# A change to a kernel

A Trainium2 kernel in Tile for eight cores. Each change is traced through the code before it is run; then its result is given, and at the end why.

## The inputs

From the reference program:

~~~python
D_MODEL = 2048
BATCH = 1
SEQ = 512
DEPTH = 1
HG_HEADS = 8
HG_HEAD_DIM = 128
HG_WIDTH = HG_HEADS * HG_HEAD_DIM
ML_HEADS = 4
ML_QK_DIM = 128
ML_V_DIM = 256
ML_QK_WIDTH = ML_HEADS * ML_QK_DIM
ML_V_WIDTH = ML_HEADS * ML_V_DIM
ML_CONV = 4
CHUNK = 64
D_FF = 5632
FFN_CONV = 3
EPS = 1e-6
SPLIT_SIZES = (HG_WIDTH, HG_WIDTH, HG_WIDTH, HG_WIDTH, 2 * ML_QK_WIDTH, ML_V_WIDTH, ML_V_WIDTH, ML_HEADS, ML_HEADS, D_MODEL, D_MODEL)
IN_WIDTH = sum(SPLIT_SIZES)
FG_OFFSET = sum(SPLIT_SIZES[:8])
kernel_name = "hybrid_hgrn2_mlstm_convffn_block"
_drawn_inputs = setup_float32
def setup_float32(seed: int = 0) -> dict:
    key = jax.random.key(0)
    ks = jax.random.split(key, 24)
    f32 = jnp.float32
    def nrm(k, shape, scale):
        return jax.random.normal(k, shape, f32) * scale
    def gains(k, shape):
        return 1.0 + nrm(k, shape, 0.05)
    b_in = nrm(ks[6], (DEPTH, IN_WIDTH), 0.02)
    b_in = b_in.at[:, FG_OFFSET:FG_OFFSET + ML_HEADS].add(jnp.linspace(3.0, 6.0, ML_HEADS, dtype=f32))
    return {
        "x": nrm(ks[0], (BATCH, SEQ, D_MODEL), 1.0),
        "norm_mix_pre": gains(ks[1], (DEPTH, D_MODEL)),
        "norm_mix_post": gains(ks[2], (DEPTH, D_MODEL)),
        "norm_ffn_pre": gains(ks[3], (DEPTH, D_MODEL)),
        "norm_ffn_post": gains(ks[4], (DEPTH, D_MODEL)),
        "w_in": nrm(ks[5], (DEPTH, D_MODEL, IN_WIDTH), D_MODEL ** -0.5),
        "b_in": b_in,
        "hg_lb_logits": nrm(ks[7], (DEPTH + 1, HG_WIDTH), 0.1),
        "hg_norm": gains(ks[8], (DEPTH, HG_WIDTH)),
        "ml_conv_w": nrm(ks[9], (DEPTH, ML_CONV, 2 * ML_QK_WIDTH), ML_CONV ** -0.5),
        "ml_conv_b": nrm(ks[10], (DEPTH, 2 * ML_QK_WIDTH), 0.02),
        "ml_norm": gains(ks[11], (DEPTH, ML_V_WIDTH)),
        "w_up_a": nrm(ks[12], (DEPTH, HG_WIDTH, D_MODEL), HG_WIDTH ** -0.5),
        "w_up_b": nrm(ks[13], (DEPTH, ML_V_WIDTH, D_MODEL), ML_V_WIDTH ** -0.5),
        "w_out": nrm(ks[14], (DEPTH, D_MODEL, D_MODEL), D_MODEL ** -0.5),
        "ffn_w_gate": nrm(ks[15], (DEPTH, D_MODEL, D_FF), D_MODEL ** -0.5),
        "ffn_w_up": nrm(ks[16], (DEPTH, D_MODEL, D_FF), D_MODEL ** -0.5),
        "ffn_conv_w": nrm(ks[17], (DEPTH, FFN_CONV, D_FF), FFN_CONV ** -0.5),
        "ffn_conv_b": nrm(ks[18], (DEPTH, D_FF), 0.02),
        "ffn_w_down": nrm(ks[19], (DEPTH, D_FF, D_MODEL), D_FF ** -0.5),
    }
def setup_float32(seed=0):
    import zlib
    import numpy as np
    out = dict(_drawn_inputs(seed))
    spreads = {}
    factors = {'hg_lb_logits': 6.629, 'ml_conv_b': 6.63, 'ffn_conv_b': 4.901}
    for name, (base, spread) in spreads.items():
        noise = np.random.default_rng([zlib.crc32(name.encode()), seed]).standard_normal(out[name].shape)
        drawn = base * np.exp(spread * noise) if base else spread * noise
        out[name] = __import__('jax').numpy.asarray(drawn.astype(out[name].dtype))
    for name, factor in factors.items():
        out[name] = (out[name] * factor).astype(out[name].dtype)
    return out
def setup_inputs():
    return {k: jnp.asarray(v).astype(jnp.bfloat16) for k, v in setup_float32(0).items()}
~~~

## The kernel

This version passes the check below. Parts that the changes do not touch are left out, as marked.

~~~python
import numpy as np
from concourse import bass, mybir
BF = mybir.dt.bfloat16
F32 = mybir.dt.float32
ALU = mybir.AluOpType
ACT = mybir.ActivationFunctionType
AX = mybir.AxisListType
ALL = ("core_a", "core_b", "hbm")
EPS = 1e-6
D = 2048
T = 512
H = 256
K1 = 1024
def input_shard_spec():
    return {
        "norm_mix_post": (None, ALL),
        "norm_ffn_pre": (None, ALL),
        "norm_ffn_post": (None, ALL),
        "hg_lb_logits": (None, ALL),
        "hg_norm": (None, ALL),
        "ml_norm": (None, ALL),
        "w_up_a": (None, None, ALL),
# ... lines 23 to 30 left out
def _tables():
    i = np.arange(128)
    le = (i[:, None] <= i[None, :])
    maskbig = np.where(le, 0.0, 1e4)
    hgmask = (le & (i[:, None] // 64 == i[None, :] // 64)).astype(np.float64)
    sel = np.zeros((8, 16))
    for r in range(8):
        sel[r, 0:8] = (np.arange(8) // 2 == r // 2)
        sel[r, 8:12] = (np.arange(4) == r // 2)
        sel[r, 12:16] = (np.arange(4) == r // 2)
    big = np.concatenate([le.astype(np.float64), maskbig, hgmask], axis=1)
    return np.eye(128, dtype=np.float32), big.astype(np.float32), sel.astype(np.float32)
def kernel(tc, ins, outs):
    nc = tc.nc
    V, S, PE, G, SP = nc.vector, nc.scalar, nc.tensor, nc.gpsimd, nc.sync
# ... lines 46 to 49 left out
    sel_d = nc.inline_tensor(sel_np, name="tab_sel")
    x_d = ins["x"][0]
    win = ins["w_in"][0].rearrange("(k p) n -> p k n", p=128)
    bin_ = ins["b_in"][0]
    GROUPS = [list(range(8))]
    with (
        tc.sbuf_pool(name="P", bufs=1) as P,
        tc.sbuf_pool(name="C", bufs=1) as C,
        tc.psum_pool(name="ps", bufs=4) as PS,
        tc.manual_schedule(),
    ):
        def at(off_k, shape, dt, name):
            return P.tile(shape, dt, name=name, offset=int(off_k * K1))
        def region(lo, hi):
            pos = [lo * K1]
            def alloc(shape, dt, name):
                n = int(np.prod(shape[1:])) * (4 if dt == F32 else 2)
                t = P.tile(shape, dt, name=name, offset=int(pos[0]))
                pos[0] += -(-n // 32) * 32
                assert pos[0] <= hi * K1, name
                return t
            return alloc
        xt = [at(4 * j, [128, D], BF, f"x{j}") for j in range(4)]
        Wiv = at(16, [128, 16, 264], BF, "Wiv")
        Wqk = at(24.5, [128, 16, 128], BF, "Wqk")
        Wf = at(28.5, [128, 16, 128], BF, "Wf")
        Wq = at(32.5, [128, 16, 128], BF, "Wq")
        Wga = at(40, [128, 16, 256], BF, "Wga")
        Wog = at(48, [128, 16, 256], BF, "Wog")
        Wgb = at(56, [128, 16, 256], BF, "Wgb")
        hT = at(64, [128, 16, T], BF, "hT")
        qkrec = at(80, [128, 8, T], BF, "qkrec")
        Wfu = at(88.5, [128, 16, 640], BF, "Wfu")
        yrec = at(111, [128, 8, 2, T], BF, "yrec")
        Wua = at(127, [128, 8, 256], BF, "Wua")
        Wub = at(131, [128, 8, 256], BF, "Wub")
        mrec = at(135, [128, 8, 2, T], BF, "mrec")
        u_a = at(160, [128, 8, 2, H], BF, "u_a")
        junk = at(152, [128, D], BF, "junk")
        xo = at(156, [128, 4, 256], BF, "xo")
        sgf = at(152, [128, T], F32, "sgf")
        kk = at(154, [128, T], F32, "kk")
        expb = at(168, [128, T], F32, "expb")
        Mbc = at(170, [128, T], F32, "Mbc")
        Dt = at(172, [128, 4, 128], F32, "Dt")
        hn = at(174, [128, 4, 128], F32, "hn")
        bcum = at(170, [128, T], F32, "bcum")
        expn = at(158, [128, T], F32, "expn")
        RX = region(0, 16)
        RU = region(176, 190.6)
        RV = region(36.5, 40)
        ident_f = C.tile([128, 128], F32, name="ident_f")
        big = C.tile([128, 384], F32, name="big")
        tri, maskbig = big[:, 0:128], big[:, 128:256]
        ident = C.tile([128, 128], BF, name="ident")
        ones_bf = C.tile([128, 128], BF, name="ones_bf")
        hgmask = C.tile([128, 128], mybir.dt.uint16, name="hgmask")
        ones_f = C.tile([128, 128], F32, name="ones_f")
        mhalf = C.tile([128, 8], F32, name="mhalf")
        epsc = C.tile([128, 1], F32, name="epsc")
        sel = C.tile([128, 16], F32, name="sel")
        prow1 = C.tile([38, 128], BF, name="prow1")
        prowf = at(172, [4, 704], BF, "prowf")
        pf = C.tile([128, 80], F32, name="pf")
        bivb = C.tile([128, 520], BF, name="bivb")
        g3b = C.tile([128, 256], BF, name="g3b")
        ld = lambda dst, src: SP.dma_start(out=dst, in_=src)
        ld(xt[0][:], x_d[0:128, :])
        ld(xt[1][:], x_d[128:256, :])
        b1 = ins["b_in"][0:1, :]
        pid = SP.partition_id()
        head = pid // 2
        qkoff = (pid // 2) * 128 + (pid % 2) * 512
        paced = []
        def big_ld(dst, src, depth=2):
            i = SP.dma_start(out=dst, in_=src)
            if len(paced) >= depth:
                tc.add_manual_dep(i.ins, paced[-depth].ins.name,
                                  mybir.DependencyInfo(mybir.DependencyClass.Sync, mybir.DependencyReason.DATA))
            paced.append(i)
        wcol = lambda dst, off, n: big_ld(dst, win[:, :, bass.ds(off, n)])
        kview = lambda n, lo, hi: ins[n][0].rearrange("(k p) n -> p k n", p=128)[:, :, lo:hi]
        S.dma_start(out=ident_f[:], in_=id_d[:, :])
        S.dma_start(out=prow1[0:16, :], in_=ins["norm_mix_pre"][0].rearrange("(k p) -> k p", p=128))
        wcol(Wga[:], pid * 256 + 7176, 256)
        ld(xt[2][:], x_d[256:384, :])
        ld(xt[3][:], x_d[384:512, :])
        bg = bin_[7176:11272].rearrange("(m r p) -> m r p", m=2, p=128)
        for m in range(2):
            ld(prow1[22 + 2 * m:24 + 2 * m, :], bg[m, bass.ds(pid * 2, 2), :])
        ld(prow1[20:21, :], b1[:, bass.ds(qkoff + 4096, 128)])
        ld(prow1[21:22, :], ins["ml_conv_b"][0:1, bass.ds(qkoff, 128)])
        ld(prow1[26:30, :], ins["ml_conv_w"][0][:, bass.ds(qkoff, 128)])
        b4 = bin_[0:4096].rearrange("(m h p) -> m h p", m=4, p=128)
        ld(prow1[16:20, :], b4[:, bass.ds(pid, 1), :].rearrange("m o p -> m (o p)"))
        wcol(Wqk[:], qkoff + 4096, 128)
        ld(prow1[30:32, :], ins["hg_lb_logits"][:, :])
        ld(prow1[32:33, :], ins["hg_norm"][:, :])
        ld(prow1[33:34, :], ins["ml_norm"][:, :])
        ld(prow1[34:36, :], ins["norm_mix_post"][0].rearrange("(b p) -> b p", p=128))
        ld(prow1[36:38, :], ins["norm_ffn_pre"][0].rearrange("(b p) -> b p", p=128))
        wcol(Wf[:], pid * 128 + 1024, 128)
        ld(xo[:], x_d.rearrange("(j p) d -> p j d", p=128)[:, :, bass.ds(pid * 256, 256)])
        ld(prowf[0:3, :], ins["ffn_conv_w"][0])
        ld(prowf[3:4, :], ins["ffn_conv_b"][0:1, :])
        ld(bivb[:, 0:128], b1[:, bass.ds(pid * 128 + 2048, 128)].broadcast_to([128, 128]))
        wcol(Wiv[:, :, 0:128], pid * 128 + 2048, 128)
        ld(bivb[:, 128:256], b1[:, bass.ds(pid * 128 + 5120, 128)].broadcast_to([128, 128]))
        ld(bivb[:, 256:264], b1[:, 7168:7176].broadcast_to([128, 8]))
        ld(Wiv[:, :, 256:264], win[:, :, 7168:7176])
        wcol(Wiv[:, :, 128:256], pid * 128 + 5120, 128)
        wcol(Wq[:], pid * 128, 128)
        ld(sel[:], sel_d[bass.ds(pid, 1), :].broadcast_to([128, 16]))
        ld(big[:], big_d[:, :])
        wcol(Wog[:, :, 0:128], pid * 128 + 6144, 128)
        ld(bivb[:, 264:392], b1[:, bass.ds(pid * 128 + 6144, 128)].broadcast_to([128, 128]))
        ld(bivb[:, 392:520], b1[:, bass.ds(pid * 128 + 3072, 128)].broadcast_to([128, 128]))
        wcol(Wog[:, :, 128:256], pid * 128 + 3072, 128)
        ld(g3b[:], ins["norm_ffn_post"][0:1, :].broadcast_to([128, 256]))
        V.memset(ones_bf[:], 1.0)
        V.memset(ones_f[:], 1.0)
        V.memset(mhalf[:], -0.5)
        V.memset(epsc[:], EPS)
        V.tensor_copy(ident[:], ident_f[:])
        def rsq(dst, src, n, scale):
            V.tensor_scalar(dst, src, scale, EPS, ALU.mult, ALU.add)
            G.tensor_tensor(out=dst, in0=dst, in1=mhalf[:, 0:n], op=ALU.pow)
        nsem = [0]
        def send(cc, dst, src):
            sem = cc.sems[nsem[0]]
            nsem[0] += 1
            inc = cc.remote_dma_broadcast_einops(dst, src, remote_sem=sem, repeat="R p f -> S p R f")
            cc.wait_inc(sem, inc, acquire=[dst])
        hsl = [slice(0, H), slice(H, T)]
        ssr = [C.tile([128, 8, 2], F32, name=f"ssr{i}") for i in range(2)]
        strec = [C.tile([128, 8, 6], F32, name=f"strec{i}") for i in range(2)]
        hqb = C.tile([128, 1], F32, name="hqb")
        ssx = C.tile([128, 4], F32, name="ssx")
        sga = C.tile([128, 2, T], BF, name="sga")
        sgb = C.tile([128, 2, T], BF, name="sgb")
        xoT = C.tile([128, 2, T], BF, name="xoT")
        uu = [u_a, None]
        W1 = region(0, 16)
        def mm16(p, W, c0, n0, n1, k0=0, k1=16):
            for k in range(k0, k1):
                PE.matmul(p[:], W[:, k, c0:c0 + 128], hT[:, k, n0:n1], start=(k == 0), stop=(k == 15))
        def proj(W, c0, n0, n1, tag="mm"):
            p = PS.tile([128, n1 - n0], F32, name="pp", tag=tag)
            mm16(p, W, c0, n0, n1)
            return p
        def gate_half(W, dst, col, hh):
            for b in range(2):
                p = proj(W, b * 128, hh * H, (hh + 1) * H)
                S.activation(dst[:, b, hsl[hh]], p[:], ACT.Sigmoid, bias=pf[:, col + b:col + b + 1])
        qab = {}
        def up_part(hh, b):
            sl = hsl[hh]
            qa = PS.tile([128, H], F32, name="qa", tag="mm")
            for r in range(8):
                PE.matmul(qa[:], Wua[:, r, b * 128:(b + 1) * 128], yrec[:, r, 0, sl], start=(r == 0), stop=(r == 7))
            qb = PS.tile([128, H], F32, name="qb", tag="mm")
            for r in range(8):
                PE.matmul(qb[:], Wub[:, r, b * 128:(b + 1) * 128], yrec[:, r, 1, sl], start=(r == 0), stop=(r == 7))
            qab[hh, b] = qa, qb
        def up_merge(cc, hh, b):
            sl = hsl[hh]
            qa, qb = qab[hh, b]
            i = 2 * hh + b
            V.tensor_tensor(m1[b][:], qa[:], sga[:, b, sl], ALU.mult)
            V.tensor_tensor(m2[b][:], qb[:], sgb[:, b, sl], ALU.mult)
            V.tensor_tensor(mg[i][:], m1[b][:], m2[b][:], ALU.add)
            send(cc, mrec[:, :, b, sl], mg[i][:])
        def wout_half(cc, hh):
            sl = hsl[hh]
            for b in range(2):
                p = PS.tile([128, H], F32, name="pmo", tag="mm")
                for i in range(16):
                    bb, r = i // 8, i % 8
                    PE.matmul(p[:], Wout[:, 2 * r + bb, b * 128:(b + 1) * 128], mrec[:, r, bb, sl],
                              start=(i == 0), stop=(i == 15))
                g1c = pf[:, 34 + b:35 + b]
                S.activation(sqs[b][:, 0, :], p[:], ACT.Square)
                V.tensor_scalar(mo1[:, b, sl], p[:], g1c, None, ALU.mult)
                S.activation(sqs[b][:, 2, :], p[:], ACT.Square, scale=g1c)
                V.tensor_tensor(sqs[b][:, 1, :], mo1[:, b, sl], xoT[:, b, sl], ALU.mult)
        def wout_stats(cc, hh):
            pst = PS.tile([128, 6], F32, name="pst", tag="ra", bufs=2)
            for jj in range(2):
                for s in (0, 2, 1):
                    for b in range(2):
                        PE.matmul(pst[:, jj * 3 + s:jj * 3 + s + 1], sqs[b][:, s, jj * 128:(jj + 1) * 128],
                                  ones_bf[:, 0:1], start=(b == 0), stop=(b == 1))
            V.tensor_copy(stt[hh][:], pst[:])
            send(cc, strec[hh][:], stt[hh][:])
        def stats(hh):
            h2 = slice(2 * hh, 2 * hh + 2)
            V.tensor_reduce(st6[:], strec[hh][:].rearrange("p r s -> p s r"), AX.X, ALU.add)
            s3 = st6[:].rearrange("p (j s) -> p j s", s=3)
            rsq(r1[:, h2], s3[:, :, 0], 2, 1.0 / D)
            bcast(r1, r1b, hh)
            V.tensor_tensor(t2[:], s3[:, :, 2], r1[:, h2], ALU.mult)
            V.scalar_tensor_tensor(t2[:], s3[:, :, 1], 2.0, t2[:], ALU.mult, ALU.add)
            V.tensor_tensor(t2[:], t2[:], r1[:, h2], ALU.mult)
            V.tensor_tensor(t2[:], t2[:], ssx[:, h2], ALU.add)
            rsq(r2[:, h2], t2[:], 2, 1.0 / D)
        def bcast(rc, rb, hh):
            pb = PS.tile([128, 2, 128], F32, name="pb", tag="ra", bufs=2)
            for jj in range(2):
                PE.matmul(pb[:, jj, :], rc[:, 2 * hh + jj:2 * hh + jj + 1].broadcast_to([128, 128]), ident_f[:],
                          start=True, stop=True)
            S.copy(rb[:, hsl[hh]], pb[:].rearrange("p j t -> p (j t)"))
        def make_u(cc, hh):
            sl = hsl[hh]
            rb = r1b[:, sl].rearrange("p (o t) -> p o t", o=1).broadcast_to([128, 2, H])
            V.tensor_tensor(x2T[:, :, sl], mo1[:, :, sl], rb, ALU.mult)
            V.tensor_tensor(x2T[:, :, sl], x2T[:, :, sl], xoT[:, :, sl], ALU.add)
            for b in range(2):
                V.tensor_scalar(us[hh][:, b, :], x2T[:, b, sl], pf[:, 36 + b:37 + b], None, ALU.mult)
                send(cc, uu[hh][:, :, b, :], us[hh][:, b, :])
        with tc.collective(
            replica_groups=GROUPS,
            shared_outs=[qkrec[:], yrec[:], mrec[:], ssr[0][:], ssr[1][:], u_a[:], strec[0][:]],
            sems=15,
        ) as cc:
            warm = PS.tile([128, 128], F32, name="warm", tag="ro", bufs=2)
            for _ in range(44):
                PE.matmul(warm[:], ones_bf[:], ones_bf[:], start=True, stop=True)
            ssp = C.tile([128, 8], F32, name="ssp")
            rx = C.tile([128, 4], F32, name="rx")
            diag = [C.tile([128, 128], BF, name=f"diag{j}") for j in range(4)]
            XS = 1152
            cj = lambda t, j: t[:, j:j + 1]
            def xss(j):
                S.activation(junk[:, 0:XS], xt[j][:, 0:XS], ACT.Square, accum_out=cj(ssp, 2 * j))
                V.scalar_tensor_tensor(junk[:, XS:], xt[j][:, XS:], 1.0, xt[j][:, XS:], ALU.mult, ALU.mult,
                                       accum_out=cj(ssp, 2 * j + 1))
            def xrs(j):
                V.tensor_tensor(cj(ssx, j), cj(ssp, 2 * j), cj(ssp, 2 * j + 1), ALU.add)
                rsq(cj(rx, j), cj(ssx, j), 1, 1.0 / D)
            def xdiag(j):
                V.tensor_scalar(diag[j][:], ident[:], cj(rx, j), None, ALU.mult)
            def xtr(hh, k):
                pt = PS.tile([128, H], F32, name="pt", tag=("ra", "ro")[k % 2], bufs=2)
                for jj in range(2):
                    j = 2 * hh + jj
                    PE.matmul(pt[:, jj * 128:(jj + 1) * 128], xt[j][:, k * 128:(k + 1) * 128], diag[j][:],
                              start=True, stop=True)
                dst = hT[:, k, hsl[hh]]
                if k % 2 == 0:
                    S.activation(dst, pt[:], ACT.Copy, scale=pf[:, k:k + 1])
                else:
                    V.tensor_scalar(dst, pt[:], pf[:, k:k + 1], None, ALU.mult)
            xss(0)
            xrs(0)
            pfp = PS.tile([128, 72], BF, name="pfp", tag="ro", bufs=2)
            PE.transpose(pfp[:, 0:16], prow1[0:16, :], ident[0:16, 0:16])
            xss(1)
            xdiag(0)
            xrs(1)
            V.tensor_copy(pf[:, 0:16], pfp[:, 0:16])
            xdiag(1)
            pga = [PS.tile([128, H], F32, name="pga", tag="mm") for _ in range(2)]
            for k in range(19):
                if k < 16:
                    xtr(0, k)
                if k in (5, 9):
                    xss(2 if k == 5 else 3)
                if k in (7, 11):
                    xrs(2 if k == 7 else 3)
                if k in (10, 14):
                    xdiag(2 if k == 10 else 3)
                if k >= 3:
                    for b in range(2):
                        mm16(pga[b], Wga, b * 128, 0, H, k - 3, k - 2)
            pqk = PS.tile([128, T], F32, name="pqk", tag="mm")
            for k in range(17):
                if k < 16:
                    xtr(1, k)
                if k >= 1:
                    PE.matmul(pqk[:, 0:H], Wqk[:, k - 1, :], hT[:, k - 1, 0:H], start=(k == 1), stop=(k == 16))
            pfp2 = PS.tile([128, 72], BF, name="pfp2", tag="ro", bufs=2)
            PE.transpose(pfp2[:, 0:38], prow1[:], ident[0:38, 0:38])
            V.tensor_copy(pf[:, 16:38], pfp2[:, 16:38])
            for b in range(2):
                S.activation(sga[:, b, 0:H], pga[b][:], ACT.Sigmoid, bias=pf[:, 22 + b:23 + b])
            V.tensor_tensor(pf[:, 38:40], pf[:, 34:36], pf[:, 36:38], ALU.mult)
            V.tensor_scalar(hqb[:], pf[:, 16:17], 0.5, None, ALU.mult)
            uq = RX([128, 3 + T], BF, "uq")
            acq = RX([128, T], F32, "acq")
            sgc = RX([128, T], BF, "sgc")
            qk1 = RX([128, T], BF, "qk1")
            qkT = RX([128, 2, T], BF, "qkT")
            G.memset(uq[:, 0:3], 0.0)
            reset = RU([128, T], BF, "reset")
            at_sb = RU([128, 4, 128], BF, "at_sb")
            kz = RU([128, 4, 2, 128], BF, "kz")
            iv = RU([128, 4, 257], BF, "iv")
            qz = RX([128, 4, 2, 128], BF, "qz")
            G.memset(reset[:], 1.0)
            G.memset(reset[:].rearrange("p (n c) -> p n c", c=64)[:, :, 0:1], 0.0)
            G.memset(iv[:, :, 256:257], 1.0)
            G.memset(at_sb[:], 0.0)
            G.memset(kz[:], 0.0)
            G.memset(qz[:], 0.0)
            p = pqk
            for k in range(16):
                PE.matmul(pqk[:, H:], Wqk[:, k, :], hT[:, k, H:], start=(k == 0), stop=(k == 15))
            S.activation(uq[:, 3:], p[:], ACT.Identity, bias=pf[:, 20:21])
            V.tensor_scalar(acq[:], uq[:, 3:], pf[:, 29:30], pf[:, 21:22], ALU.mult, ALU.add)
            for j in range(3):
                V.scalar_tensor_tensor(acq[:], uq[:, j:j + T], pf[:, 26 + j:27 + j], acq[:], ALU.mult, ALU.add)
            S.activation(sgc[:], acq[:], ACT.Sigmoid)
            V.tensor_tensor(qk1[:], acq[:], sgc[:], ALU.mult)
            send(cc, qkrec[:], qk1[:])
            SP.dma_start(out=qkT[:], in_=qkrec[:, bass.ds(head * 2, 2), :])
            big_ld(Wgb[:], win[:, :, bass.ds(pid * 256 + 9224, 256)])
            big_ld(Wua[:], kview("w_up_a", 0, 256))
            big_ld(Wub[:], kview("w_up_b", 0, 256))
            qT, kT = qkT[:, 0, :], qkT[:, 1, :]
            lbc = C.tile([128, 3], F32, name="lbc")
            dl = C.tile([128, 1], F32, name="dl")
            V.tensor_tensor(dl[:], pf[:, 30:31], pf[:, 31:32], ALU.subtract)
            S.activation(lbc[:, 0:1], dl[:], ACT.Sigmoid)
            S.activation(lbc[:, 1:2], dl[:], ACT.Sigmoid, scale=-1.0)
            V.tensor_scalar(lbc[:, 2:3], lbc[:, 1:2], -1.0, None, ALU.mult)
            g8 = C.tile([128, 4, 8], F32, name="g8")
            gt = C.tile([128, 4, 2], F32, name="gt")
            thq = RX([128, T], BF, "thq")
            ki = RX([128, T], BF, "ki")
            ke = RX([128, 8, 64], BF, "ke")
            kef = ke[:].rearrange("p n c -> p (n c)")
            ebv = expb[:].rearrange("p (n c) -> p n c", c=64)
            piv = {}
            def iv_mm(j):
                piv[j] = p = PS.tile([128, 264], F32, name="piv", tag="mm")
                for k in range(16):
                    PE.matmul(p[:], hT[:, k, j * 128:(j + 1) * 128], Wiv[:, k, :], start=(k == 0), stop=(k == 15))
            def iv_evac(j):
                V.tensor_tensor(iv[:, j, 0:256], piv[j][:, 0:256], bivb[:, 0:256], ALU.add)
            def g8_evac(j):
                V.tensor_tensor(g8[:, j, :], piv[j][:, 256:264], bivb[:, 256:264], ALU.add)
# ... lines 391 to 394 left out
            V.tensor_tensor_scan(bcum[:], reset[:], sgf[:], 0.0, ALU.mult, ALU.add)
            S.activation(expn[:], bcum[:], ACT.Exp, scale=-1.0)
            S.activation(expb[:], bcum[:], ACT.Exp)
            iv_mm(0)
            pff = PS.tile([128, 24], BF, name="pff", tag="ro", bufs=2)
            for i in range(6):
                w = 128 if i < 5 else 64
                PE.transpose(pff[0:w, 4 * i:4 * i + 4], prowf[:, i * 128:i * 128 + w], ident[0:4, 0:4])
            g8_evac(0)
            iv_evac(0)
            V.tensor_copy(pf[:, 40:60], pff[:, 0:20])
            V.tensor_copy(pf[0:64, 60:64], pff[0:64, 20:24])
            iv_mm(1)
            V.tensor_tensor(ki[:], kk[:], expn[:], ALU.mult)
            V.tensor_tensor(ke[:], ki[:].rearrange("p (n c) -> p n c", c=64),
                            ebv[:, :, 63:64].broadcast_to([128, 8, 64]), ALU.mult)
            V.tensor_copy(hgmask[:], big[:, 256:384])
            g8_evac(1)
            iv_evac(1)
            g1 = C.tile([128, 4], F32, name="g1")
            lnw = C.tile([128, 1], F32, name="lnw")
            ebase = C.tile([128, 4], F32, name="ebase")
            V.memset(ebase[:], float(np.e))
            S.activation(lnw[:], ones_f[:, 0:1], ACT.Ln)
            for b in range(2):
                px = PS.tile([128, T], BF, name="px", tag="ra", bufs=2)
                for j in range(4):
                    PE.transpose(px[:, j * 128:(j + 1) * 128], xo[:, j, b * 128:(b + 1) * 128], ident[:])
                V.tensor_copy(xoT[:, b, :], px[:])
            iv_mm(2)
            g8_evac(2)
            iv_evac(2)
            pk = PS.tile([128, 4, 128], BF, name="pk", tag="ro", bufs=2)
            for i in range(4):
                PE.transpose(pk[:, i, :], kef[:, i * 128:(i + 1) * 128], ident[:])
            S.copy(kz[0:64, :, 0, :], pk[0:64])
            S.copy(kz[64:128, :, 1, :], pk[64:128])
            Wout = at(152, [128, 16, 256], BF, "Wout")
            for c in range(0, 16, 4):
                big_ld(Wout[:, c:c + 4, :], kview("w_out", 0, 256)[:, c:c + 4, :])
            for c in range(0, 16, 2):
                big_ld(Wfu[:, c:c + 2, :], kview("ffn_w_up", 0, 640)[:, c:c + 2, :])
            iv_mm(3)
            g8_evac(3)
            lf = C.tile([128, 4], F32, name="lf")
            Bc = C.tile([128, 4], F32, name="Bc")
            ac = C.tile([128, 4], F32, name="ac")
            em = C.tile([128, 4], F32, name="em")
            lnc = C.tile([128, 1], F32, name="lnc")
            V.memset(lnc[:], 0.5 * float(np.log(128.0)))
            V.tensor_tensor(g8[:], g8[:], sel[:, 8:16].rearrange("p (o h) -> p o h", o=1).broadcast_to([128, 4, 8]),
                            ALU.mult)
            V.tensor_reduce(gt[:], g8[:].rearrange("p j (g h) -> p j g h", h=4), AX.X, ALU.add)
# ... lines 448 to 452 left out
            pq = PS.tile([128, T], F32, name="pq", tag="mm")
            mm16(pq, Wq, 0, 0, T, 0, 4)
            pkv = [PS.tile([128, 4, 128], F32, name=f"pkv{i}", tag=("ro", "ra")[i], bufs=2) for i in range(2)]
            def kv_mm(n):
                PE.matmul(pkv[n // 4][:, n % 4, :], kz[:, n // 2, n % 2, :], iv[:, n // 2, 0:128], start=True, stop=True)
            Sb = RU([128, 7, 128], BF, "Sb")
            Sf = RU([128, 2, 128], F32, "Sf")
            def state(n):
                p = pkv[n // 4][:, n % 4, :]
                if n == 0:
                    V.tensor_copy(Sf[:, 1, :], p)
                else:
                    V.scalar_tensor_tensor(Sf[:, (n + 1) % 2, :], Sf[:, n % 2, :], ebv[:, n, 63:64], p,
                                           ALU.mult, ALU.add)
                G.tensor_copy(Sb[:, n, :], Sf[:, (n + 1) % 2, :])
            pog = []
            og_at = [0, 0]
            def og(n):
                for _ in range(n):
                    j, k = og_at
                    if j == 4:
                        return
                    if k == 0:
                        pog.append(PS.tile([128, 256], F32, name="pog", tag="mm"))
                    PE.matmul(pog[j][:], hT[:, k, j * 128:(j + 1) * 128], Wog[:, k, :], start=(k == 0), stop=(k == 15))
                    og_at[1] += 1
                    if og_at[1] == 16:
                        og_at[0], og_at[1] = j + 1, 0
            ogs = RU([128, 4, 256], BF, "ogs")
            th = P.tile([128, 4, 256], BF, name="th", offset=1056)
            def og_evac(j):
                V.tensor_tensor(ogs[:, j, :], pog[j][:], bivb[:, 264:520], ALU.add)
                S.activation(th[:, j, :], ogs[:, j, :], ACT.Tanh, scale=0.5)
            for n in range(7):
                kv_mm(n)
            mm16(pq, Wq, 0, 0, T, 4, 8)
            state(0)
            state(1)
            V.scalar_tensor_tensor(lf[:], fgv, 0.0, g1[:], ALU.min, ALU.subtract)
            pB = PS.tile([128, 4], F32, name="pB", tag="ro", bufs=2)
            PE.matmul(pB[:], tri, lf[:], start=True, stop=False, skip_group_check=True)
            for j in range(3):
                PE.matmul(pB[:, j + 1:4], ones_f[:], lf[:, 0:3 - j], start=False, stop=(j == 2), skip_group_check=True)
            for n in range(2, 4):
                state(n)
            V.tensor_tensor(ac[:], igv, pB[:], ALU.subtract)
            V.tensor_copy(Bc[:], pB[:])
            for n in range(4, 7):
                state(n)
            mm16(pq, Wq, 0, 0, T, 8, 12)
            pa = PS.tile([128, T], F32, name="pa", tag="ra", bufs=2)
            for j in range(4):
                PE.matmul(pa[:, j * 128:(j + 1) * 128], ac[:, j:j + 1].broadcast_to([128, 128]), ident_f[:],
                          start=True, stop=True)
            V.tensor_tensor_scan(Mbc[:], ones_f[:, 0:1].broadcast_to([128, T]), pa[:], 0.0, ALU.mult, ALU.max)
            mm16(pq, Wq, 0, 0, T, 12, 16)
            S.activation(thq[:], pq[:], ACT.Tanh, scale=0.5, bias=hqb[:])
            psT = PS.tile([128, 4, 128], F32, name="psT", tag="ro", bufs=2)
            for j in range(4):
                sl = slice(j * 128, (j + 1) * 128)
                PE.matmul(psT[:, j, :], kT[:, sl], qT[:, sl], start=True, stop=True)
            pk2 = PS.tile([128, 3, 128], BF, name="pk2", tag="ro", bufs=2)
            for j in range(3):
                PE.transpose(pk2[:, j, :], kT[:, j * 128:(j + 1) * 128], ident[:])
            ss4 = C.tile([128, 4], F32, name="ss4")
            jk = RX([128, 128], BF, "jk")
            po = {}
            def hg_out(hh):
                po[hh] = p = PS.tile([128, 2, 128], F32, name="po", tag="ra", bufs=2)
                for jj in range(2):
                    j = 2 * hh + jj
                    PE.matmul(p[:, jj, :], at_sb[:, j, :], iv[:, j, 0:128], start=True, stop=False)
                    if j:
                        PE.matmul(p[:, jj, :], qz[:, j, 0, :], Sb[:, 2 * j - 1, :], start=False, stop=False)
                    PE.matmul(p[:, jj, :], qz[:, j, 1, :], Sb[:, 2 * j, :], start=False, stop=True)
                for jj in range(2):
                    S.activation(jk[:], p[:, jj, :], ACT.Square, accum_out=ss4[:, 2 * hh + jj:2 * hh + jj + 1])
# ... lines 530 to 536 left out
            e5 = C.tile([128, 5], F32, name="e5")
            Mend = Mbc[:].rearrange("p (j t) -> p j t", t=128)[:, :, 127]
            def dts(hh):
                for j in (2 * hh, 2 * hh + 1):
                    Mj = Mbc[:, j * 128:(j + 1) * 128]
                    V.scalar_tensor_tensor(Dt[:, j, :], Mj, ac[:, j:j + 1], maskbig, ALU.subtract, ALU.max)
                S.activation(Db[:, 2 * hh:2 * hh + 2, :], Dt[:, 2 * hh:2 * hh + 2, :], ACT.Exp, scale=-1.0)
            def pms(hh):
                h2 = slice(2 * hh, 2 * hh + 2)
                V.tensor_tensor(Pm[:, h2, :], psT[:, h2, :], Db[:, h2, :], ALU.mult)
            def gbe(j):
                S.activation(gb[:, j, :], Mbc[:, 128 * j + 128:128 * j + 256], ACT.Exp, scale=-1.0,
                             bias=Mbc[:, 128 * j + 127:128 * j + 128])
# ... lines 550 to 564 left out
            pc = PS.tile([128, 3, 129], F32, name="pc", tag="mm")
            for j in range(3):
                PE.matmul(pc[:, j, :], kt2[:, j, :], iv[:, j, 128:257], start=True, stop=True)
            V.tensor_copy(Cf[:, 1, :], pc[:, 0, :])
            G.tensor_copy(Cb[:, 0, :], Cf[:, 1, :])
            pM = PS.tile([128, 4], F32, name="pM", tag="ro", bufs=2)
            for j in range(4):
                PE.matmul(pM[:, j:j + 1], Mbc[:, j * 128:(j + 1) * 128], ident_f[:, 0:1], start=True, stop=True)
            V.tensor_tensor(em[:], pM[:], Bc[:], ALU.add)
            S.activation(em[:], em[:], ACT.Exp, scale=-1.0, bias=lnc[:])
            dts(1)
            pat = PS.tile([128, 4, 128], F32, name="pat", tag="ra", bufs=2)
            for i in range(4):
                for c in range(2):
                    PE.matmul(pat[:, i, 64 * c:64 * c + 64], ki[:, i * 128:(i + 1) * 128],
                              qz[:, i, c, 64 * c:64 * c + 64], start=True, stop=True)
            gbe(1)
            gbe(2)
# ... lines 583 to 590 left out
            SQ = 0.5 * 128.0 ** -0.5
            ssl = C.tile([128, 4], F32, name="ssl")
            den = C.tile([128, 4], F32, name="den")
            rden = C.tile([128, 4], F32, name="rden")
            sst = C.tile([128, 8, 2], F32, name="sst")
            ssum = C.tile([128, 2], F32, name="ssum")
            rdb = C.tile([128, 4], F32, name="rdb")
            rda = C.tile([128, 4], F32, name="rda")
            ybt = P.tile([128, 4, 128], BF, name="ybt", offset=3104)
            yg = RX([128, 4, 128], BF, "yg")
            ya = P.tile([128, T], BF, name="ya", offset=4128)
            yb = RX([128, T], BF, "yb")
            dga = [P.tile([128, 128], BF, name=f"dga{j}", offset=int(K1 * (168 + j / 4))) for j in range(4)]
            dgb = [P.tile([128, 128], BF, name=f"dgb{j}", offset=int(K1 * (169 + j / 4))) for j in range(4)]
            def ml_out(hh):
                pn = PS.tile([128, 2, 129], F32, name="pn", tag="mm")
                h2 = slice(2 * hh, 2 * hh + 2)
                for j in (2 * hh, 2 * hh + 1):
                    jj = j - 2 * hh
                    PE.matmul(pn[:, jj, :], Pm[:, j, :], iv[:, j, 128:257], start=True, stop=(j == 0))
                    if j:
                        PE.matmul(pn[:, jj, :], qp[:, j - 1, :], Cb[:, j - 1, :], start=False, stop=True)
                V.scalar_tensor_tensor(den[:, h2], pn[:, :, 128], -1.0, em[:, h2], ALU.mult, ALU.max)
                V.tensor_tensor(den[:, h2], den[:, h2], pn[:, :, 128], ALU.max)
# ... lines 615 to 619 left out
            def hg_norm(hh):
                h2 = slice(2 * hh, 2 * hh + 2)
                rsq(rda[:, h2], ss4[:, h2], 2, SQ * SQ / 128)
                V.scalar_tensor_tensor(ogs[:, h2, 128:256], th[:, h2, 128:256], 1.0, ogs[:, h2, 128:256], ALU.add, ALU.mult)
                V.tensor_tensor(yg[:, h2, :], po[hh][:], ogs[:, h2, 128:256], ALU.mult)
                for j in (2 * hh, 2 * hh + 1):
                    V.tensor_scalar(dga[j][:], ident[:], rda[:, j:j + 1], None, ALU.mult)
            def ml_norm(hh):
                h2 = slice(2 * hh, 2 * hh + 2)
                V.scalar_tensor_tensor(ybt[:, h2, :], th[:, h2, 0:128], 1.0, hn[:, h2, :], ALU.add, ALU.mult)
                V.tensor_tensor(sst[:], ssr[hh][:], sel[:, 0:8].rearrange("p (r o) -> p r o", o=1).broadcast_to([128, 8, 2]),
                                ALU.mult)
                V.tensor_reduce(ssum[:], sst[:].rearrange("p r s -> p s r"), AX.X, ALU.add)
                rsq(rdb[:, h2], ssum[:], 2, 1.0 / 256)
                for j in (2 * hh, 2 * hh + 1):
                    V.tensor_scalar(dgb[j][:], ident[:], rdb[:, j:j + 1], None, ALU.mult)
            def y_send(hh, which):
                src, dg, dst, gain, sc = ((yg, dga, ya, 32, 0.5 * SQ), (ybt, dgb, yb, 33, 0.5))[which]
                py = PS.tile([128, H], F32, name="py", tag="ro", bufs=2)
                for jj in range(2):
                    PE.matmul(py[:, jj * 128:(jj + 1) * 128], src[:, 2 * hh + jj, :], dg[2 * hh + jj][:], start=True, stop=True)
                V.tensor_scalar(dst[:, hsl[hh]], py[:], pf[:, gain:gain + 1], sc, ALU.mult, ALU.mult)
                send(cc, yrec[:, :, which, hsl[hh]], dst[:, hsl[hh]])
            og(8)
            ml_out(0)
            og_evac(0)
            hg_out(0)
            og(4)
            ml_out(1)
            og(8)
            og_evac(1)
            hg_out(1)
            hg_norm(0)
            og(14)
            y_send(0, 0)
            ml_norm(0)
            og(100)
            og_evac(2)
            og_evac(3)
            hg_norm(1)
            pgb = [PS.tile([128, H], F32, name="pgb", tag="mm") for _ in range(2)]
            y_send(0, 1)
            mm16(pgb[0], Wgb, 0, 0, H, 0, 8)
            y_send(1, 0)
            ml_norm(1)
            mm16(pgb[0], Wgb, 0, 0, H, 8, 16)
            mm16(pgb[1], Wgb, 128, 0, H, 0, 8)
            y_send(1, 1)
            mm16(pgb[1], Wgb, 128, 0, H, 8, 16)
            for b in range(2):
                S.activation(sgb[:, b, 0:H], pgb[b][:], ACT.Sigmoid, bias=pf[:, 24 + b:25 + b])
            Wfg = at(16, [128, 16, 640], BF, "Wfg")
            Wtl = at(36, [128, 16, 128], BF, "Wtl")
            for c in range(0, 16, 2):
                big_ld(Wfg[:, c:c + 2, :], kview("ffn_w_gate", 0, 640)[:, c:c + 2, :])
            for c in range(0, 16, 8):
                big_ld(Wtl[:, c:c + 8, 0:64], kview("ffn_w_gate", 640, 704)[:, c:c + 8, :])
                big_ld(Wtl[:, c:c + 8, 64:128], kview("ffn_w_up", 640, 704)[:, c:c + 8, :])
            m1 = [W1([128, H], BF, f"m1{i}") for i in range(2)]
            m2 = [W1([128, H], BF, f"m2{i}") for i in range(2)]
            mg = [W1([128, H], BF, f"mg{i}") for i in range(4)]
            mo1 = W1([128, 2, T], BF, "mo1")
            us = [W1([128, 2, H], BF, f"us{i}") for i in range(2)]
            sqs = [W1([128, 3, H], BF, f"sqs{i}") for i in range(2)]
            x2T = W1([128, 2, T], BF, "x2T")
            x2s = W1([128, 4, 256], BF, "x2s")
            stt = [C.tile([128, 6], F32, name=f"stt{i}") for i in range(2)]
            r1 = C.tile([128, 4], F32, name="r1")
            r2 = C.tile([128, 4], F32, name="r2")
            t2 = C.tile([128, 2], F32, name="t2")
            st6 = C.tile([128, 6], F32, name="st6")
            r1b = at(15, [128, T], BF, "r1b")
            for b in range(2):
                up_part(0, b)
                up_merge(cc, 0, b)
            gate_half(Wga, sga, 22, 1)
            wout_half(cc, 0)
            pgb = [PS.tile([128, H], F32, name="pgb", tag="mm") for _ in range(2)]
            mm16(pgb[0], Wgb, 0, H, T, 0, 12)
            wout_stats(cc, 0)
            mm16(pgb[0], Wgb, 0, H, T, 12, 16)
            mm16(pgb[1], Wgb, 128, H, T)
            for b in range(2):
                S.activation(sgb[:, b, H:], pgb[b][:], ACT.Sigmoid, bias=pf[:, 24 + b:25 + b])
            stats(0)
            up_part(1, 0)
            make_u(cc, 0)
            up_merge(cc, 1, 0)
            up_part(1, 1)
            up_merge(cc, 1, 1)
        arec = at(40, [128, 8, 6, T], BF, "arec")
        uu[1] = at(168, [128, 8, 2, H], BF, "u_b")
        Wd = at(111, [128, 8, 5, 256], BF, "Wd")
        Wdt = at(131, [128, 4, 256], BF, "Wdt")
        wd = ins["ffn_w_down"][0].rearrange("(r f) e -> f r e", f=704)
        for i in range(5):
            for r in range(0, 8, 4):
                big_ld(Wd[:, r:r + 4, i, :], wd[i * 128:(i + 1) * 128, r:r + 4, :])
        for par in range(2):
            big_ld(Wdt[64 - 64 * par:128 - 64 * par, :, :],
# ... lines 720 to 729 left out
        gp = [C.tile([128, 2 + H], BF, name=f"gp{i}") for i in range(2)]
        halo = C.tile([128, 6, 2], BF, name="halo")
        def ffn_mm(W, c0, hh):
            p = PS.tile([128, H], F32, name="pf", tag="mm")
            for i in range(16):
                b, r = i // 8, i % 8
                PE.matmul(p[:], W[:, 2 * r + b, c0:c0 + 128], uu[hh][:, r, b, :], start=(i == 0), stop=(i == 15))
            return p
        def ffn_evac(cc, i, hh, pg, pu):
# ... lines 739 to 743 left out
            P_ = slice(0, 128 if i < 5 else 64)
            O_ = P_ if i < 5 else slice(64, 128)
# ... lines 746 to 757 left out
        def ffn_block(cc, i, hh):
            if i < 5:
                pg = ffn_mm(Wfg, i * 128, hh)
                pu = ffn_mm(Wfu, i * 128, hh)
            else:
                pg = pu = ffn_mm(Wtl, 0, hh)
            ffn_evac(cc, i, hh, pg, pu)
        def tails(hh):
            for m in range(4):
                S.copy(arec[0:64, 2 * m, 5, hsl[hh]], arec[64:128, 2 * m + 1, 5, hsl[hh]])
# ... lines 768 to 795 left out
        with tc.collective(replica_groups=GROUPS, shared_outs=[frec[:], x2r[:]], sems=5) as cc:
            for b in range(2):
                px = PS.tile([128, 4, 128], BF, name="px2", tag="ra", bufs=2)
                for j in range(4):
                    PE.transpose(px[:, j, :], x2T[:, b, j * 128:(j + 1) * 128], ident[:])
                V.tensor_copy(x2s[:, :, b * 128:(b + 1) * 128], px[:])
            send(cc, x2r[:].rearrange("p r j e -> p r (j e)"), x2s[:].rearrange("p j e -> p (j e)"))
            W3 = region(152, 160)
# ... lines 804 to 807 left out
            s3 = C.tile([128, 4], F32, name="s3")
            r3 = C.tile([128, 4], F32, name="r3")
            def down(j):
                sl = slice(j * 128, (j + 1) * 128)
                p = PS.tile([128, 256], F32, name="pd", tag="mm")
                for i in range(5):
                    for r in range(8):
                        PE.matmul(p[:], arec[:, r, i, sl], Wd[:, r, i, :], start=(i == 0 and r == 0), stop=False)
                for m in range(4):
                    PE.matmul(p[:], arec[:, 2 * m, 5, sl], Wdt[:, m, :], start=False, stop=(m == 3))
                V.tensor_tensor(ffs[j][:, 0:128].bitcast(BF), p[:], g3b[:], ALU.mult)
                S.activation(jk3[:], p[:], ACT.Square, accum_out=ffs[j][:, 128:129])
                send(cc, frec[:, :, j, :], ffs[j][:])
            def final(j):
                V.tensor_reduce(s3[:, j:j + 1], frec[:, :, j, 128:129].rearrange("p r o -> p o r"), AX.X, ALU.add)
                rsq(r3[:, j:j + 1], s3[:, j:j + 1], 1, 1.0 / D)
                o = ot[j % 2][:].rearrange("p (r e) -> p r e", r=8)
                ff = frec[:, :, j, 0:128].bitcast(BF)
                NS = 6
                S.activation(o[:, NS:], ff[:, NS:, :], ACT.Copy, scale=r3[:, j:j + 1])
                V.tensor_scalar(o[:, 0:NS], ff[:, 0:NS, :], r3[:, j:j + 1], None, ALU.mult)
                G.tensor_tensor(out=o[:, NS:], in0=o[:, NS:], in1=x2r[:, NS:, j, :], op=ALU.add)
                V.tensor_tensor(o[:, 0:NS], o[:, 0:NS], x2r[:, 0:NS, j, :], ALU.add)
                SP.dma_start(out=out[0, j * 128:(j + 1) * 128, 0:NS * 256], in_=ot[j % 2][:, 0:NS * 256])
                SP.dma_start(out=out[0, j * 128:(j + 1) * 128, NS * 256:], in_=ot[j % 2][:, NS * 256:])
# ... lines 833 to 841 left out
~~~

## The check

Each version is built for the chip and then run in the instruction-level simulator with its race detector on. The run must end, and the outputs must be finite and agree with the reference within bounds. A version can fail by a data race, a semaphore race, a deadlock, NaN or inf, wrong values, a read of memory that it has not written, or a refusal by the build. The simulator fills memory that was never written with NaN and refuses most reads of bytes that still belong to an earlier tile. Tile gives a tile its slot at its first write; tiles of one tag take their slots in the order in which the code first writes them, while other ready work may be reordered; a deadlock over slots is found when the kernel is built.

## Change 1, to the kernel above

~~~diff
--- before.py
+++ after.py
@@ -86,7 +86,7 @@
         mrec = at(135, [128, 8, 2, T], BF, "mrec")
         u_a = at(160, [128, 8, 2, H], BF, "u_a")
         junk = at(152, [128, D], BF, "junk")
-        xo = at(156, [128, 4, 256], BF, "xo")
+        xo = at(108.5, [128, 4, 256], BF, "xo")
         sgf = at(152, [128, T], F32, "sgf")
         kk = at(154, [128, T], F32, "kk")
         expb = at(168, [128, T], F32, "expb")
@@ -149,7 +149,6 @@
         ld(prow1[34:36, :], ins["norm_mix_post"][0].rearrange("(b p) -> b p", p=128))
         ld(prow1[36:38, :], ins["norm_ffn_pre"][0].rearrange("(b p) -> b p", p=128))
         wcol(Wf[:], pid * 128 + 1024, 128)
-        ld(xo[:], x_d.rearrange("(j p) d -> p j d", p=128)[:, :, bass.ds(pid * 256, 256)])
         ld(prowf[0:3, :], ins["ffn_conv_w"][0])
         ld(prowf[3:4, :], ins["ffn_conv_b"][0:1, :])
         ld(bivb[:, 0:128], b1[:, bass.ds(pid * 128 + 2048, 128)].broadcast_to([128, 128]))
@@ -165,6 +164,7 @@
         ld(bivb[:, 264:392], b1[:, bass.ds(pid * 128 + 6144, 128)].broadcast_to([128, 128]))
         ld(bivb[:, 392:520], b1[:, bass.ds(pid * 128 + 3072, 128)].broadcast_to([128, 128]))
         wcol(Wog[:, :, 128:256], pid * 128 + 3072, 128)
+        ld(xo[:], x_d.rearrange("(j p) d -> p j d", p=128)[:, :, bass.ds(pid * 256, 256)])
         ld(g3b[:], ins["norm_ffn_post"][0:1, :].broadcast_to([128, 256]))
         V.memset(ones_bf[:], 1.0)
         V.memset(ones_f[:], 1.0)
@@ -197,8 +197,8 @@
             p = PS.tile([128, n1 - n0], F32, name="pp", tag=tag)
             mm16(p, W, c0, n0, n1)
             return p
-        def gate_half(W, dst, col, hh):
-            for b in range(2):
+        def gate_half(W, dst, col, hh, blocks):
+            for b in blocks:
                 p = proj(W, b * 128, hh * H, (hh + 1) * H)
                 S.activation(dst[:, b, hsl[hh]], p[:], ACT.Sigmoid, bias=pf[:, col + b:col + b + 1])
         qab = {}
@@ -272,8 +272,10 @@
             sems=15,
         ) as cc:
             warm = PS.tile([128, 128], F32, name="warm", tag="ro", bufs=2)
-            for _ in range(44):
-                PE.matmul(warm[:], ones_bf[:], ones_bf[:], start=True, stop=True)
+            def keep_warm(n):
+                for _ in range(n):
+                    PE.matmul(warm[:], ones_bf[:], ones_bf[:], start=True, stop=True)
+            keep_warm(44)
             ssp = C.tile([128, 8], F32, name="ssp")
             rx = C.tile([128, 4], F32, name="rx")
             diag = [C.tile([128, 128], BF, name=f"diag{j}") for j in range(4)]
@@ -292,6 +294,8 @@
                 pt = PS.tile([128, H], F32, name="pt", tag=("ra", "ro")[k % 2], bufs=2)
                 for jj in range(2):
                     j = 2 * hh + jj
+                    if j == 1 and k == 0:
+                        keep_warm(22)
                     PE.matmul(pt[:, jj * 128:(jj + 1) * 128], xt[j][:, k * 128:(k + 1) * 128], diag[j][:],
                               start=True, stop=True)
                 dst = hT[:, k, hsl[hh]]
@@ -303,24 +307,25 @@
             xrs(0)
             pfp = PS.tile([128, 72], BF, name="pfp", tag="ro", bufs=2)
             PE.transpose(pfp[:, 0:16], prow1[0:16, :], ident[0:16, 0:16])
+            keep_warm(22)
             xss(1)
             xdiag(0)
             xrs(1)
             V.tensor_copy(pf[:, 0:16], pfp[:, 0:16])
             xdiag(1)
             pga = [PS.tile([128, H], F32, name="pga", tag="mm") for _ in range(2)]
-            for k in range(19):
+            for k in range(20):
                 if k < 16:
                     xtr(0, k)
-                if k in (5, 9):
-                    xss(2 if k == 5 else 3)
-                if k in (7, 11):
-                    xrs(2 if k == 7 else 3)
-                if k in (10, 14):
+                if k in (6, 11):
+                    xss(2 if k == 6 else 3)
+                if k in (8, 13):
+                    xrs(2 if k == 8 else 3)
+                if k in (10, 15):
                     xdiag(2 if k == 10 else 3)
-                if k >= 3:
+                if k >= 4:
                     for b in range(2):
-                        mm16(pga[b], Wga, b * 128, 0, H, k - 3, k - 2)
+                        mm16(pga[b], Wga, b * 128, 0, H, k - 4, k - 3)
             pqk = PS.tile([128, T], F32, name="pqk", tag="mm")
             for k in range(17):
                 if k < 16:
@@ -355,6 +360,7 @@
             for k in range(16):
                 PE.matmul(pqk[:, H:], Wqk[:, k, :], hT[:, k, H:], start=(k == 0), stop=(k == 15))
             S.activation(uq[:, 3:], p[:], ACT.Identity, bias=pf[:, 20:21])
+            gate_half(Wga, sga, 22, 1, (0,))
             V.tensor_scalar(acq[:], uq[:, 3:], pf[:, 29:30], pf[:, 21:22], ALU.mult, ALU.add)
             for j in range(3):
                 V.scalar_tensor_tensor(acq[:], uq[:, j:j + T], pf[:, 26 + j:27 + j], acq[:], ALU.mult, ALU.add)
@@ -416,11 +422,6 @@
             ebase = C.tile([128, 4], F32, name="ebase")
             V.memset(ebase[:], float(np.e))
             S.activation(lnw[:], ones_f[:, 0:1], ACT.Ln)
-            for b in range(2):
-                px = PS.tile([128, T], BF, name="px", tag="ra", bufs=2)
-                for j in range(4):
-                    PE.transpose(px[:, j * 128:(j + 1) * 128], xo[:, j, b * 128:(b + 1) * 128], ident[:])
-                V.tensor_copy(xoT[:, b, :], px[:])
             iv_mm(2)
             g8_evac(2)
             iv_evac(2)
@@ -659,13 +660,16 @@
             hg_norm(1)
             pgb = [PS.tile([128, H], F32, name="pgb", tag="mm") for _ in range(2)]
             y_send(0, 1)
-            mm16(pgb[0], Wgb, 0, 0, H, 0, 8)
+            mm16(pgb[0], Wgb, 0, 0, H)
             y_send(1, 0)
             ml_norm(1)
-            mm16(pgb[0], Wgb, 0, 0, H, 8, 16)
-            mm16(pgb[1], Wgb, 128, 0, H, 0, 8)
+            mm16(pgb[1], Wgb, 128, 0, H)
+            for b in range(2):
+                px = PS.tile([128, T], BF, name="px", tag="ra", bufs=2)
+                for j in range(4):
+                    PE.transpose(px[:, j * 128:(j + 1) * 128], xo[:, j, b * 128:(b + 1) * 128], ident[:])
+                V.tensor_copy(xoT[:, b, :], px[:])
             y_send(1, 1)
-            mm16(pgb[1], Wgb, 128, 0, H, 8, 16)
             for b in range(2):
                 S.activation(sgb[:, b, 0:H], pgb[b][:], ACT.Sigmoid, bias=pf[:, 24 + b:25 + b])
             Wfg = at(16, [128, 16, 640], BF, "Wfg")
@@ -692,7 +696,7 @@
             for b in range(2):
                 up_part(0, b)
                 up_merge(cc, 0, b)
-            gate_half(Wga, sga, 22, 1)
+            gate_half(Wga, sga, 22, 1, (1,))
             wout_half(cc, 0)
             pgb = [PS.tile([128, H], F32, name="pgb", tag="mm") for _ in range(2)]
             mm16(pgb[0], Wgb, 0, H, T, 0, 12)
~~~

### Trace

1. The diff, hunk by hunk.
 - `xo` moves from offset 156 to 108.5 KiB; its load moves to after the second `Wog` load on SP.
 - `gate_half` gains `blocks`.
 - `keep_warm(n)` writes `warm` (tag "ro"): 44, then 22 after the `pfp` transpose, then 22 inside `xtr(0, 0)` at `j == 1`.
 - The first loop becomes `range(20)`: statistics for x tiles 2 and 3 move, and the `pga` matmuls lag by 4.
 - `gate_half(Wga, sga, 22, 1, (0,))` is added after the `uq` activation (tag "mm", `sga[:, 0, 256:512]`).
 - The `px` block (tag "ra", `xo` to `xoT`) moves from before `iv_mm(2)` to after the `pgb[1]` matmuls, whose halves are merged.
 - The later `gate_half` keeps block 1 only.

2. Does `xo` at 108.5 overlap a tile? `xo` is 4*256*2 = 2048 B, hence 108.5 to 110.5 KiB. `Wfu` is 16*640*2 = 20480 B from 88.5, ending exactly at 108.5. `yrec` starts at 111; `qkrec` ends at 88. `Wd` begins at 111 and `arec` ends at 88. No printed tile intersects. Some tiles (`Db`, `Pm`, `qp` and others) are made in left-out lines, so their offsets cannot be checked. The old place would have been overwritten by `Wout` (152 to 160) before the new `px`; the move removes that conflict.

3. Is anything dependent on the old `xo` place? `Wout` also covers `sgf`, `kk` and `expn`. Its DMA still follows the readers of those, among them the `ki` multiply on `kk` and `expn`; with `xo` gone it has fewer predecessors, but each remaining overlap is a tile that Tile tracks itself.

4. Who fills `xo` before `PE.transpose(px...)`? The moved `ld(xo[:], ...)` writes the full [128, 4, 256] tile, and it is emitted far before the transposes. The load is plain SP with matching BF types, and `big_ld` pacing does not include it. The paced loads ahead of it on SP wait only for earlier loads. No cycle forms.

5. `warm` slots. Tag "ro" has two: `warm` first, `pfp` second. The third "ro" tile is `pt` at k = 1, because k = 0 uses "ra". Could `pt` at k = 1 need the slot while `warm` still has uses? The last `keep_warm(22)` is in `xtr(0, 0)`, ahead of `xtr(0, 1)` in program and PE order. For hh = 1, j is 2 or 3, so the branch never repeats. The condition holds exactly once, at j = 1, k = 0.

6. The warm matmuls sit between the two matmuls of `pt` at k = 0. Could their start flag disturb `pt`? The clear covers the bank written, and `warm` is a separate tile in its own bank; the Trainium skill says a `first_mm` clear reaches only the output's 2 KiB bank. The two `pt` matmuls each complete alone on separate columns. `warm` is never read, and its operands come from the `ones_bf` memset.

7. The first loop by hand. k = 0: `xtr(0, 0)`, no `mm16`. k = 4: `xtr(0, 4)`, then `mm16(pga[b], ..., 0, 1)` with start at index 0. k = 10: index 6. k = 19: index 15 with stop. Sixteen indices, each of whose `hT[:, k, 0:256]` was written four trips earlier. Are the diagonals ready? Tile 2: `xss` at 6, `xrs` at 8, `xdiag` at 10. Tile 3: 11, 13, 15. All precede `xtr(1, 0)`. `junk` and the `ssp` columns keep their roles.

8. Early `gate_half` inputs. `hT[:, :, 256:512]` is complete after `xtr(1, 15)`; `pf[:, 22:23]` comes from `V.tensor_copy(pf[:, 16:38], ...)`; `Wga` is loaded and lies at 40 to 48, which is reused only by the later `arec`. It writes `sga[:, 0, 256:512]`, in pool C, and its reader is `up_merge(cc, 1, 0)`. Block 1 still comes from the late call, before `up_merge(cc, 1, 1)`. Both halves of both blocks have one writer each.

9. Does the extra "mm" tile block? First writes: `pga` 0, `pga` 1, `pqk`, new `pp`: four slots, so the new one needs no release. The next waits for `pga` 0, read by the sigmoid already emitted; then `pga` 1; then `pqk`, read by the `uq` activation, itself ahead of the new sigmoid on ScalarE. Then `pp`, read by that sigmoid, whose PE work is already queued. None of those readers awaits a later tile. Lines 391 to 394 are left out, but these releases do not depend on them.

10. Late "mm" order with one `pp` fewer: `qa`, `qb`, `qa`, `qb`, `pp`, `pmo`, `pmo`, `pgb`, `pgb`, `qa`, `qb`, `qa`, `qb`. Taking each fourth predecessor: `pp` waits for `qa(0,0)`, read by `up_merge(0,0)`; `pgb[0]` for `qb(0,1)`, read by `up_merge(0,1)`; `pgb[1]` for `pp`; `qa(1,0)` for the first `pmo`; `qa(1,1)` for `pgb[0]`, whose sigmoid precedes `stats(0)`. Every reader is emitted earlier than the claimant.

11. The moved `px` on "ra". Its predecessors among printed tiles are `po[0]` and `po[1]`. Their readers are the Square activations in `hg_out` and the `yg` multiplies in `hg_norm(0)` and `hg_norm(1)`, both emitted before `px`. Does `hg_norm(1)` need PE work behind `px`? It needs `ss4`, `th`, `ogs` and `po[1]`; `og(100)` finishes the output gate first. `ml_norm(1)`, ahead of the `px` copies on VectorE, needs `ssr[1]`, whose sending lines in `ml_out` are partly left out, but that call comes earlier on every core. `pst` later takes a slot released by a `px` copy.

12. `px` legality: bf16 transposes of 128 columns from SBUF into a 1 KiB PSUM row, then VectorE to SBUF bf16. The Trainium skill allows a transpose to write its input dtype, with pairs aligned here. `xoT` is first read in `wout_half(cc, 0)`, after the copies.

13. Merged `pgb` groups: `mm16(pgb[0], Wgb, 0, 0, H)` runs k 0 to 15 with defaults, start and stop correct; `pgb[1]` likewise. `send` calls keep their number and order, so the semaphore indices are unchanged.

14. Weighing. No printed line gives a fault. The riskiest new access is the late read of `xo`, closed by `xo = at(108.5, ...)` lying between the end of `Wfu` at 108.5 and `yrec` at 111; next is the prolonged `warm`, closed by its last use preceding the "ro" `pt` of k = 1. The remaining doubt is a left-out tile in that gap. The forecast is a pass.

Verdict before the run: it passes the check (chance of passing: 90 in 100).

### Result

The version passed the check.

## Why change 1 passed

A near version deadlocked:

~~~text
concourse.bass_interp.DeadlockException: Deadlock detected!
Tile u_a_123 (needed by I-202, InstRemoteDMABroadcastHostgenTriggerAnt from kernel.py::269) is waiting for a slot of tag 'offset=163840 bytes=8192 bufs=1 align_bytes=32' of pool 'P' (bufs=1); live tiles on the bytes of that tag's free slots: xo_125.
If tiles on the same bytes must be live at the same time, give one of them other bytes, for example with offset= or a larger ring window.
Core 0, ins I-203, InstRegisterAlu from kernel.py::269 deadlocked waiting for instruction I-202, InstRemoteDMABroadcastHostgenTriggerAnt from kernel.py::269 to start in instruction I-203
[cut]
~~~

From that version to this one:

~~~diff
--- before.py
+++ after.py
@@ -87,5 +87,5 @@
         u_a = at(160, [128, 8, 2, H], BF, "u_a")
         junk = at(152, [128, D], BF, "junk")
-        xo = at(160, [128, 4, 256], BF, "xo")
+        xo = at(108.5, [128, 4, 256], BF, "xo")
         sgf = at(152, [128, T], F32, "sgf")
         kk = at(154, [128, T], F32, "kk")
~~~

`xo` is loaded on SP before `with tc.collective(` and, after this change, last read by the late `px` transposes inside it. Its bytes must therefore be free of every tile that is live in that span. The line that secures this is `xo = at(108.5, [128, 4, 256], BF, "xo")`. The tile is 4*256*2 = 2048 B, so it fills 108.5 to 110.5 KiB. `Wfu` ends at 108.5 and `yrec` starts at 111.

The near version had `xo = at(160, ...)`. `u_a` is 8*2*256*2 = 8192 B from 160 KiB, so `xo` lay in its first 2 KiB. Counting back from the hunk header +272 (`sems=15,`), the message's kernel.py::269 is `with tc.collective(`, whose `shared_outs` lists `u_a[:]`. The message says I-202 there waits for the slot at offset=163840 (160 KiB) while `xo_125` is live, and I-203 waits for I-202. The last read of `xo` is written inside the collective, and in this kernel, where `tc.manual_schedule()` keeps each engine's written order, the release cannot precede the entry.

The rule comes from the message and the line that it names: tiles live together need separate bytes, and a shared output needs its slot at the collective's entry, well before `make_u` sends into it. In the kernel before change 1, `xo` at 156 to 158 KiB was also clear of `u_a`. A deadlock over slots is found when the kernel is built, so no output was computed.

On a chip. No chip run of this version is shown, and a pass in the simulator leaves that open.

The trace in hindsight. Step 2 decided it: the sum for `xo`, the end of `Wfu` at 108.5 and `yrec` at 111 recount correctly and exclude `u_a`. The trace did not see that `u_a` is claimed at the collective's entry, but disjoint bytes cover that too.

Step 2 is false in "would have been overwritten by `Wout`": Tile does not hand a live tile's bytes to another tile. `Wout` at 152 to 160 KiB would wait for `xo` to be released, as the near message shows for `u_a`. That placement was not run.

Steps 2, 9 and 11 touch left-out lines; the pass settles the doubt about an unseen tile in the gap at 108.5 and about the slots there for this build.

To carry over. When a tile is loaded before a collective and last read inside it, compare its bytes with every buffer in `shared_outs` from the collective's entry, not from that buffer's first visible send, and with tiles loaded before the new read.
